# A change to a kernel

A Trainium2 kernel in raw Bass. Each change is traced through the code before it is run; then its result is given, and at the end why.

## The inputs

From the reference program:

~~~python
D_MODEL = 2048
BATCH = 1
SEQ = 256
DEPTH = 2
DEC_BATCH = 8
DEC_SEQ = 1
PAST_LEN = 2048
PAGE_SIZE = 128
N_EVEN = (DEPTH + 1) // 2
N_ODD = DEPTH // 2
HEAD_DIM = 128
H_A = D_MODEL // (2 * HEAD_DIM)
DK_A = HEAD_DIM
DV_A = HEAD_DIM
H_B = D_MODEL // (2 * HEAD_DIM)
DH_B = HEAD_DIM
MOBA_BLOCK = 256
MOBA_TOPK = 3
MOBA_QCHUNK = 16
ROT_DIM = DH_B // 4
ROPE_THETA = 500000.0
H_C = 8
DK_C = D_MODEL // H_C
DV_C = D_MODEL // H_C
RET_THETA = 10000.0
SCAN_CHUNK = 64
D_FF = 256 * ((8 * D_MODEL // 3 + 255) // 256)
CONV_W = 3
EPS = 1e-6
A_W = H_A * DK_A
B_W = H_B * DH_B
EVEN_IN = 4 * A_W + 3 * B_W
ODD_IN = 2 * H_C * DK_C + 2 * H_C * DV_C
PAGES_PER_BLOCK = MOBA_BLOCK // PAGE_SIZE
kernel_name = 'hgrn2_moba_retention_convffn_step'
_drawn_inputs = setup_inputs
def setup_inputs(seed: int = 0) -> dict:
    key = jax.random.key(seed)
    ks = jax.random.split(key, 24)
    f32 = jnp.float32
    n_pages = PAST_LEN // PAGE_SIZE
    used = DEC_BATCH * n_pages
    n_pool = used + max(1, used // 4)
    def nrm(k, shape, s):
        return jax.random.normal(k, shape, f32) * s
    perm = jax.random.permutation(ks[0], n_pool)
    page_table = perm[:used].reshape(DEC_BATCH, n_pages).astype(jnp.int32)
    return {
        'x_prompt': nrm(ks[1], (BATCH, SEQ, D_MODEL), 1.0),
        'x_sample': nrm(ks[2], (DEC_BATCH, DEC_SEQ, D_MODEL), 1.0),
        'cache_k': nrm(ks[3], (N_EVEN, n_pool, PAGE_SIZE, H_B, DH_B), 1.0),
        'cache_v': nrm(ks[4], (N_EVEN, n_pool, PAGE_SIZE, H_B, DH_B), 1.0),
        'page_table': page_table,
        'state_hgrn': nrm(ks[5], (N_EVEN, DEC_BATCH, H_A, DK_A, DV_A), 0.5),
        'state_ret': nrm(ks[6], (N_ODD, DEC_BATCH, H_C, DK_C, DV_C), 1.0),
        'state_conv': nrm(ks[7], (DEPTH, DEC_BATCH, CONV_W - 1, D_FF), 1.0),
        'norm_mix': 1.0 + nrm(ks[8], (DEPTH, D_MODEL), 0.05),
        'norm_ffn': 1.0 + nrm(ks[9], (DEPTH, D_MODEL), 0.05),
        'norm_final': 1.0 + nrm(ks[10], (D_MODEL,), 0.05),
        'w_in_even': nrm(ks[11], (N_EVEN, D_MODEL, EVEN_IN), D_MODEL ** -0.5),
        'w_out_even': nrm(ks[12], (N_EVEN, A_W + B_W, D_MODEL), (A_W + B_W) ** -0.5),
        'gn_hgrn': 1.0 + nrm(ks[13], (N_EVEN, A_W), 0.05),
        'lb_hgrn': nrm(ks[14], (N_EVEN, A_W), 0.5),
        'w_in_odd': nrm(ks[15], (N_ODD, D_MODEL, ODD_IN), D_MODEL ** -0.5),
        'w_out_odd': nrm(ks[16], (N_ODD, H_C * DV_C, D_MODEL), (H_C * DV_C) ** -0.5),
        'gn_ret': 1.0 + nrm(ks[17], (N_ODD, H_C * DV_C), 0.05),
        'w_ffn_in': nrm(ks[18], (DEPTH, D_MODEL, 2 * D_FF), D_MODEL ** -0.5),
        'conv_w': nrm(ks[19], (DEPTH, CONV_W, D_FF), CONV_W ** -0.5),
        'conv_b': nrm(ks[20], (DEPTH, D_FF), 0.01),
        'w_ffn_out': nrm(ks[21], (DEPTH, D_FF, D_MODEL), D_FF ** -0.5),
    }
def setup_inputs(seed=0):
    import zlib
    import numpy as np
    out = dict(_drawn_inputs(seed))
    spreads = {}
    factors = {'conv_b': 7.269}
    for name, (base, spread) in spreads.items():
        noise = np.random.default_rng([zlib.crc32(name.encode()), seed]).standard_normal(out[name].shape)
        drawn = base * np.exp(spread * noise) if base else spread * noise
        out[name] = jnp.asarray(drawn.astype(out[name].dtype))
    for name, factor in factors.items():
        out[name] = (out[name] * factor).astype(out[name].dtype)
    return out
~~~

## The kernel

This version passes the check below. Parts that the changes do not touch are left out, as marked.

~~~python
from contextlib import ExitStack
import numpy as np
import concourse.bass as bass
from concourse import mybir
F32 = mybir.dt.float32
F32R = mybir.dt.float32r
I32 = mybir.dt.int32
ALU = mybir.AluOpType
ACT = mybir.ActivationFunctionType
AX_X = mybir.AxisListType.X
P = 128
SEQ, DEC = 256, 8
TOK = SEQ + DEC
D_MODEL, D_FF = 2048, 5632
MT = D_MODEL // P
FT = D_FF // P
HEADS = 8
PAGES = 16
PAGE = 128
BLOCKS = 8
TOPK = 3
CHUNK = 64
NCH = SEQ // CHUNK
LEVELS = 6
EPS = 1e-6
RK = 256
SLOTS = 8
UNIT = 4 * P
BIG = 1e30
# ... lines 30 to 35 stand in the diff
V_GNH = 5 * MT
V_GNR = V_GNH + HEADS
V_CONV = V_GNR + 2 * HEADS
V_ALL = V_CONV + 2 * 4 * FT
Z_QB, Z_KB, Z_VB, Z_QA, Z_FA, Z_IA, Z_GA = (HEADS * n for n in range(7))
ZE = 7 * HEADS
Z_Q, Z_K, Z_V, Z_G = range(0, 8, 2)
ZH = 8
ZO = ZH * HEADS
class Steps:
    def __init__(self, sem, names):
        self.sem, self.names, self.K = sem, list(names), len(names)
        self.index = {n: k + 1 for k, n in enumerate(self.names)}
        assert len(self.index) == self.K
        self.next = 0
    def start(self, engine):
        engine.sem_inc(self.sem, 1)
    def one(self, name):
        assert self.names[self.next % self.K] == name, (self.names[self.next % self.K], name)
        self.next += 1
        return 1
# ... lines 57 to 60 left out
class Phase:
    def __init__(self, kind, weights, first, tiles, ktu, src, t0):
        self.kind, self.w, self.first, self.n, self.ktu, self.src, self.t0 = kind, weights, first, tiles, ktu, src, t0
        self.u0 = 4 * t0
    def end(self):
        return self.t0 + self.n
def hybrid_step(nc, x_in, vecs, conv_state, w_even_in, w_even_out, w_odd_in, w_odd_out, w_f0_in, w_f0_o0, w_f0_o1,
                w_f0_o2, w_f1_in, w_f1_o0, w_f1_o1, w_f1_o2, cache_k, cache_v, page_table, state_hgrn, state_ret,
                c_ident, c_eye8, c_eye4, c_pairs, c_eye, c_blk, c_causal, c_rope_b, c_perm, c_rope_c, c_decay, c_sdec, c_gamma,
                c_level, c_reset, y_out, kT_out, vT_out, hgrn_p_out, hgrn_s_out, ret_p_out, ret_s_out, conv_out):
    ctx = ExitStack()
    with ctx:
        def sb(name, shape, dt=F32, stack=ctx):
            return stack.enter_context(nc.sbuf_tensor(name, shape, dt))
        def sem(name):
            return ctx.enter_context(nc.semaphore(name))
        with ExitStack() as part:
            EL = sb("EL", [P, LEVELS, SEQ], F32, part)
            Sst = sb("Sst", [P, NCH, P], F32, part)
            rows8 = sb("rows8", [P, 8, P], F32, part)
            S0 = sb("S0", [P, DEC, P], F32, part)
        vm8, om = rows8[0:8, :, :], rows8[32:40, :, :].rearrange("p b e -> p (b e)")
        raw = sb("raw", [P, SLOTS, UNIT])
# ... lines 84 to 89 stand in the diff
            sm = sb("sm", [P, 384], F32, part)
            pT = sb("pT", [P, 384], F32, part)
            vtok = sb("vtok", [P, 2, P], F32, part)
            blk = sb("blk", [P, 2 * P], F32, part)
            mx2 = sb("mx2", [P, 2], F32, part)
            nmx = sb("nmx", [P, 2], F32, part)
            lsum = sb("lsum", [P, 2], F32, part)
            rl = sb("rl", [P, 2], F32, part)
        with ExitStack() as part:
            G = sb("G", [P, DEC, BLOCKS, HEADS], F32, part)
            cmp = sb("cmp", [P, DEC, BLOCKS, HEADS], F32, part)
            rank = sb("rank", [P, DEC, BLOCKS, HEADS], F32, part)
        sb("ring_space", [P, 2 * SLOTS, UNIT])
        x = sb("x", [P, MT, TOK])
        hA = (sb("hA_hi", [P, MT, TOK], F32R), sb("hA_lo", [P, MT, TOK], F32R))
        vec = sb("vec", [P, V_ALL])
        with ExitStack() as part:
            v_spare0 = sb("v_spare0", [P, HEADS * P], F32, part)
        rstd = sb("rstd", [P, TOK])
        acc = sb("acc", [P, TOK])
        sq = sb("sq", [P, TOK])
# ... lines 111 to 114 left out
        with ExitStack() as part:
            def se(name, shape, dt=F32):
                return sb(name, shape, dt, part)
# ... lines 118 to 120 left out
            with ExitStack() as sub:
# ... lines 122 to 140 left out
            with ExitStack() as sub:
# ... lines 142 to 145 left out
            with ExitStack() as sub:
# ... lines 147 to 173 left out
        with ExitStack() as part:
            def so(name, shape, dt=F32):
                return sb(name, shape, dt, part)
# ... lines 177 to 200 left out
        with ExitStack() as part:
            def sf(name, shape, dt=F32):
                return sb(name, shape, dt, part)
# ... lines 204 to 213 left out
        st = [ctx.enter_context(nc.psum_tensor(f"stream{n}", [P, 512], F32)) for n in range(2)]
        m = [ctx.enter_context(nc.psum_tensor(f"mix{n}", [P, 512], F32)) for n in range(6)]
        phases = []
        def add(kind, w, first, tiles, ktu, src):
            phases.append(Phase(kind, w, first, tiles, ktu, src, phases[-1].end() if phases else 0))
            return phases[-1]
        E_IN = add("z_even", w_even_in, 0, ZE, 4, hA)
        E_OUT = add("out_norm_hB", w_even_out, 0, MT, 4, hA)
        def ffn(w_in, w_o, last):
            a = [add("ffn_hid1", w_in, 0, 2 * CHUNKS[0], 4, hB),
# ... lines 224 to 227 left out
                 add(last, w_o[2], 0, MT, 3, hid1)]
# ... lines 229 to 242 left out
        raw_landed = [sem(f"raw_landed{n}") for n in range(SLOTS // 2)]
        hi_done, lo_done, unit_used, tile_free = sem("hi_done"), sem("lo_done"), sem("unit_used"), sem("tile_free")
# ... lines 245 to 303 left out
        def col(t):
            return vec[:, bass.ds(t, 1)]
# ... lines 306 to 311 left out
        def _(sp):
# ... lines 313 to 315 left out
            def hgrn_states():
                sp.wait_ge(lo_done, 4 * ZE)
# ... lines 318 to 337 left out
            def load_pair(p, i):
                for half in range(4):
                    n = p.ktu * P
                    row = i * 2 + (p.first + half // 2)
                    if not (isinstance(i, int) and p is phases[0] and i == 0):
                        row = row if isinstance(i, int) else sp.snap(row)
                        sp.wait_ge(lo_done, i * 8 + (p.u0 + 2 * half + 2 - SLOTS))
                        if p is E_OUT and isinstance(i, int):
                            raw_released(half)
                    src = p.w[bass.ds(row, 1), half % 2, :, :].rearrange("o p (s n) -> p (o s) n", s=2)
                    sp.dma_start(raw[:, 2 * half:2 * half + 2, 0:n], src).then_inc(raw_landed[half], 16)
            for p in phases:
                peeled = p is E_IN or p is E_OUT
                if p is E_OUT:
                    hgrn_states()
                if peeled:
                    load_pair(p, 0)
                with sp.Fori(1 if peeled else 0, p.n // 2) as i:
                    load_pair(p, i)
            for c in range(4):
                sp.wait_ge(y_ready, 4 * c + 4)
                sp.dma_start(y_out[:, 4 * c:4 * c + 4, :], x[:, 4 * c:4 * c + 4, :]).then_inc(y_stored, 16)
            sp.wait_ge(y_stored, 64)
        @block.tensor
        def _(pe):
# ... lines 363 to 369 stand in the diff
                for k in range(4):
                    pe.wait_ge(lo_done, 8 * i + (p.u0 + 4 * j + k + 1))
                    for q in range(p.ktu):
                        kt, c = k * p.ktu + q, slice(q * P, (q + 1) * P)
                        hi, lo = whi[:, 4 * j + k, c], wlo[:, 4 * j + k, c]
                        first, last = kt == 0, kt == 4 * p.ktu - 1
                        if p is E_IN and isinstance(i, int) and i == 0 and j == 0:
# ... lines 377 to 382 stand in the diff
                    ins.then_inc(unit_used, 1)
            def stream(p, a, b):
                with pe.Fori(a, b) as i:
                    for j in range(2):
                        stream_tile(p, i, j)
            def norm_sum(n):
                if n < 4:
                    pe.wait_ge(NV.sem, NV.before(MT * n))
                    pe.wait_ge(NA.sem, NA.before(MT * n))
                else:
                    pe.wait_ge(XV.sem, XV.before(MT))
                mm(m[5][:, 0:TOK], ones[:, :], acc[:, :], start=True, stop=True).then_inc(norm_summed, 1)
            def stream_under_norm(p, n):
                pe.wait_ge(NV.sem, NV.before(MT * n - 1))
                pe.wait_ge(NA.sem, NA.before(MT * n - 1))
                stream_tile(p, 0, 0, last_k=n)
                norm_sum(n)
                stream_tile(p, 0, 1)
                stream(p, 1, p.n // 2)
            def rope(first, turn0):
                for half in range(2):
                    for t in range(4):
# ... lines 405 to 407 left out
                        mm(m[t][0:32, 0:TOK], perm[:, :], ze[0:32, first + 4 * half + t, :], start=True, stop=True).then_inc(RP, 1)
            def attention_scores(h):
# ... lines 410 to 412 left out
                mm(st[1][:, 0:P], q_[:, 0:P], k_[:, 0:P], start=True, stop=False, skip_group_check=True)
                mm(st[1][:, P:384], q_[:, P:SEQ], k_[:, 0:SEQ], start=False, stop=True, skip_group_check=True)\
# ... lines 415 to 426 left out
            def attention_out(h):
                pe.wait_ge(BA.sem, BA.at("pT", h))
                mm(st[1][:, 0:SEQ], vtok[:, 0, :], pT[:, 0:SEQ], start=True, stop=False, skip_group_check=True)
                mm(st[1][:, P:SEQ], vtok[:, 1, :], pT[:, SEQ:384], start=False, stop=True, skip_group_check=True)\
                    .then_inc(BP.sem, BP.one("o"))
            def value_pages(b, first, last):
                if first == 0:
# ... lines 434 to 436 left out
                for g in range(first, last):
                    n = PAGES * b + g
                    pe.wait_ge(v_landed[n % VSLOTS], 16 * (n // VSLOTS + 1))
                    for j in range(4):
                        ins = mm(st[0][32 * j:32 * j + 8, 0:2 * P], Pb[:, g * HEADS:(g + 1) * HEADS], v_slot(n)[:, j * 2 * P:(j + 1) * 2 * P],
                                 start=(g == 0), stop=(g == PAGES - 1), tile_position=(0, 32 * j))
                    ins.then_inc(v_used, 1)
            def value_columns(b):
# ... lines 445 to 447 left out
                for h in range(HEADS):
                    ins = mm(m[5][:, SEQ + h:SEQ + h + 1], om[:, h * P:(h + 1) * P], ones[32:40, 0:1], start=(h == 0), stop=(h == HEADS - 1),
                             skip_group_check=True)
                ins.then_inc(o8_ready, 1)
            def hgrn_head(h):
# ... lines 453 to 466 left out
                for c, banks in enumerate(((0, 1), (3, 4))):
                    for l in range(LEVELS + 1):
                        s = slice(c * P, (c + 1) * P)
                        k_, q_ = (EL[:, l, s], QE[:, l, s]) if l < LEVELS else (ka[par][:, s], ze[:, Z_QA + h, s])
                        ins = mm(m[banks[l // 4]][:, (l % 4) * P:(l % 4 + 1) * P], k_, q_, start=(l % 4 == 0),
# ... lines 472 to 477 left out
                for c in range(NCH):
                    r = slice((c % 2) * CHUNK, (c % 2 + 1) * CHUNK)
                    ins = mm(m[4 - c % 2][:, (c // 2) * P:(c // 2 + 1) * P], hk[r, c // 2, :], hv[r, c // 2, :], start=(c < 2),
                             stop=(c >= NCH - 2), skip_group_check=True)
                ins.then_inc(HP.sem, HP.one("U"))
                for k, w in enumerate("ab"):
                    mm(m[1 + k][:, :], kv8[:, 0:P], vm8[:, 4 * k:4 * k + 4, :], start=True, stop=True)\
# ... lines 485 to 488 left out
                for c in range(2):
                    mm(m[5][:, c * P:(c + 1) * P], hv[:, c, :], Aatt[:, c, :], start=(c == 0), stop=False, skip_group_check=True)
                for c in range(1, NCH):
                    ins = mm(m[5][:, c * CHUNK:(c + 1) * CHUNK], Sst[:, c - 1, :], qdec[:, c * CHUNK:(c + 1) * CHUNK],
# ... lines 493 to 496 left out
                for b in range(DEC):
                    ins = mm(m[3][0:8, 0:P], qm[:, b, :], S0[:, b, :], start=(b == 0), stop=(b == DEC - 1))
# ... lines 499 to 501 left out
                mm(m[4][:, 0:8], so8[:, :], ident[0:8, 0:8], start=True, stop=True).then_inc(HP.sem, HP.one("so_turned"))
                value_pages(h, 12, 16)
                pe.wait_ge(HA.sem, HA.at("square", h))
                mm(m[0][:, 0:TOK], ones[:, :], t1[:, :], start=True, stop=True).then_inc(HP.sem, HP.one("ssum"))
                attention_out(h)
                value_columns(h)
            def retention_stage(h, par, stage):
# ... lines 509 to 516 left out
                elif stage == 1:
                    pe.wait_ge(QV.sem, QV.at("kx2", h))
                    for d in range(2):
                        mm(m[0][:, 0:SEQ], kr[:, d, 0:P], qr[:, d, 0:SEQ], start=(d == 0), stop=False, skip_group_check=True)
                    for d in range(2):
                        ins = mm(m[0][:, SEQ:384], kr[:, d, P:SEQ], qr[:, d, P:SEQ], start=False, stop=(d == 1), skip_group_check=True)
# ... lines 523 to 532 left out
                elif stage == 2:
                    pe.wait_ge(QV.sem, QV.at("att", h))
                    pe.wait_ge(QA.sem, QA.at("v_rows", h))
                    for e in range(2):
                        mm(m[3][:, e * SEQ:(e + 1) * SEQ], rv[:, 0, e * P:(e + 1) * P], aT[:, 0:SEQ], start=(e == 0),
                           stop=False, skip_group_check=True)
                        ins = mm(m[3][:, e * SEQ + P:(e + 1) * SEQ], rv[:, 1, e * P:(e + 1) * P], aT[:, SEQ:384], start=False,
# ... lines 540 to 542 left out
                    for d in range(2):
                        for s in range(2):
                            ins = mm(m[4][:, d * RK:(d + 1) * RK], rk_[:, s, d * P:(d + 1) * P], rv[:, s, :],
# ... lines 546 to 557 left out
                elif stage == 5:
                    pe.wait_ge(QA.sem, QA.at("ro3", h))
                    for e in range(2):
                        ins = mm(m[0][:, e * 8:(e + 1) * 8], ro4[:, e * P:(e + 1) * P], eye4[:, :], start=(e == 0), stop=(e == 1),
# ... lines 562 to 564 left out
                    for e in range(2):
                        ins = mm(m[1][:, 0:TOK], ones[:, :], roT[:, e, :], start=(e == 0), stop=(e == 1))
                    ins.then_inc(QP.sem, QP.one("ssum"))
                elif stage == 6:
                    pe.wait_ge(QA.sem, QA.at("square", h))
                    for e in range(2):
                        ins = mm(m[2][:, 0:TOK], ones[:, :], kr[:, e, :], start=(e == 0), stop=(e == 1))
                    ins.then_inc(QP.sem, QP.one("vsum"))
            def sample_updates(d, banks):
                for q in range(4):
                    r = slice(32 * q, 32 * q + 8)
                    mm(m[banks[q]][:, :], rkv[r, d * P:(d + 1) * P], rvm[r, :, :], start=True, stop=True, tile_position=(32 * q, 0))\
                        .then_inc(QP.sem, QP.one(f"kv{d}_{q}"))
            def sample_out(d):
                for b in range(DEC):
                    c = 32 * (b % 4)
                    ins = mm(m[3][c:c + 8, 0:RK], rqm[:, d, b, :], R0[:, d, b, :], start=(b < 4 and d == 0),
# ... lines 582 to 585 left out
            for j in range(2):
                stream_tile(E_IN, 0, j)
                if j == 0:
                    pe.wait_ge(first_squares, 4)
                    for t in range(MT):
                        ins = mm(m[5][:, 0:TOK], ones[:, :], ze[:, t, :], start=(t == 0), stop=(t == MT - 1))
                    ins.then_inc(norm_summed, 1)
            stream(E_IN, 1, 4)
            pe.wait_ge(tile_free, HEADS)
            rope(Z_QB, 0)
            pe.wait_ge(RV.sem, RV.before(HEADS))
            for h in range(HEADS):
                ins = tr(m[4 + h // 4][0:8, (h % 4) * P:(h % 4 + 1) * P], ze[:, Z_QB + h, SEQ:TOK], ident[:, :])
            ins.then_inc(q8_turned, 1)
            def spread_query():
                for k in range(2):
                    ins = mm(m[4 + k][:, :], ones[0:8, :], qm8[:, k * 512:(k + 1) * 512], start=True, stop=True)
                ins.then_inc(q_spread, 1)
            pe.wait_ge(q_picked, 1)
            spread_query()
            for j in range(2):
                stream_tile(E_IN, 4, j)
# ... lines 608 to 614 stand in the diff
                        spread_query()
            stream(E_IN, 26, 28)
            pe.wait_ge(tile_free, ZE)
            pe.wait_ge(q_copied, DEC)
            rope(Z_KB, HEADS)
            pe.wait_ge(RV.sem, RV.before(2 * HEADS))
            pe.wait_ge(s_saved, DEC)
            pe.wait_ge(SV.sem, SV.at("qk"))
            mm(m[0][:, 0:64], ones[:, :], qk[:, :, :], start=True, stop=True).then_inc(SP_.sem, SP_.one("own"))
            Sv = S[:, :, :, :].rearrange("p b (j two) h -> p b j two h", two=2)
            for k in range(2):
                ins = mm(m[1][:, :], ones[:, :], Sv[:, :, :, k, :], start=(k == 0), stop=(k == 1))
            ins.then_inc(SP_.sem, SP_.one("gates"))
            pe.wait_ge(SV.sem, SV.at("tmax"))
            tr(m[2][0:64, 0:P], mxt[:, :, :].rearrange("p b h -> p (b h)"), ident[:, :]).then_inc(SP_.sem, SP_.one("mxT"))
            pe.wait_ge(SV.sem, SV.at("diag"))
            mm(m[3][:, 0:64], ones[0:64, :], dg[:, :], start=True, stop=True).then_inc(SP_.sem, SP_.one("mxb"))
            pe.wait_ge(SV.sem, SV.at("tsum"))
            mm(m[4][:, 0:64], ones[:, :], mxt[:, :, :], start=True, stop=True).then_inc(SP_.sem, SP_.one("den"))
            pe.wait_ge(SV.sem, SV.before(1))
            for h in range(HEADS):
# ... lines 636 to 650 left out
            def project(h, s):
                stream_tile(O_IN, h * (ZH // 2) + s // 2, s % 2)
            pe.wait_ge(NV.sem, NV.before(MT * 2 - 1))
            pe.wait_ge(NA.sem, NA.before(MT * 2 - 1))
            stream_tile(O_IN, 0, 0, last_k=2)
# ... lines 656 to 672 left out
            stream(O_OUT, 0, MT // 2)
            for p in F1:
                if p.src is not hB:
                    pe.wait_ge(FV.sem, FV.before(p.need))
                if p is F1[0]:
                    stream_under_norm(p, 3)
                else:
                    stream(p, 0, p.n // 2)
            norm_sum(4)
        @block.scalar
        def _(act):
            A = nc.scalar.activation
            for steps in (NA, FA, BA, GA, HA, SA, TA, QA, IA):
                steps.start(act)
            for dst, src in consts:
                act.dma_start(dst, src).then_inc(const_landed, 16)
            def hi_tile(p, i, j):
                for k in range(4):
                    if k % 2 == 0:
                        act.wait_ge(raw_landed[2 * j + k // 2], 16 * i + 16 * (p.u0 // 8 + 1))
                    if not (isinstance(i, int) and p.u0 + 8 * i == 0):
# ... lines 694 to 699 stand in the diff
                A(tile(dst[0], t), tile(x, t), ACT.Copy, scale=col(t + g)).then_inc(NA.sem, NA.one("hi"))
            def rough_root(n):
                act.wait_ge(IV.sem, IV.at("var", n))
                A(sq[:, :], var[:, :], ACT.Ln).then_inc(IA.sem, IA.one("ln"))
                act.wait_ge(IA.sem, IA.at("ln", n))
                A(rstd[:, :], sq[:, :], ACT.Exp, scale=-0.5).then_inc(IA.sem, IA.one("rough"))
            def evac(p, i, j):
                t = 2 * i + j
                if p.kind.startswith("out_"):
                    n, g = p.norm
                    act.wait_ge(tile_free, t + (p.t0 + 1))
                    if p.kind == "out_final":
                        act.wait_ge(XV.sem, XV.before(t))
                        A(sq[:, :], tile(x, t), ACT.Square).then_inc(NFA, 1)
                    else:
                        norm_tile(n, t, g, hB if p.kind == "out_norm_hB" else hA)
                elif p.kind.startswith("ffn") and j == 0:
                    pair = i + p.pair0
                    act.wait_ge(FV.sem, FV.before(pair + FT * p.layer))
                    A(ab_s[:, :, 0:2], tile(cst, pair, 0, 2 * DEC).rearrange("p (b c) -> p b c", c=2), ACT.Copy)\
                        .then_inc(FA.sem, FA.one("history"))
                elif p.kind.startswith("ffn"):
# ... lines 722 to 725 left out
                    A(tile(cout, pair, 0, PAD), ab[:, SEQ:SEQ + PAD], ACT.Copy).then_inc(FA.sem, FA.one("new_p"))
                    A(tile(cout, pair, PAD, PAD + 2 * DEC).rearrange("p (b c) -> p b c", c=2), ab_s[:, :, 1:3], ACT.Copy)\
# ... lines 728 to 731 left out
                    A(tile(hid1[0] if p.kind == "ffn_hid1" else hA[0], i), ug[:, :], ACT.Copy).then_inc(FA.sem, FA.one("hid_hi"))
            def body(p):
                with act.Fori(0, p.n // 2 - 1) as i:
                    for j in range(2):
                        hi_tile(p, i + 1, j)
                        evac(p, i, j)
            def turn_over(p, nxt):
                for j in range(2):
                    if nxt is not None:
                        hi_tile(nxt, 0, j)
                    evac(p, p.n // 2 - 1, j)
            def attention_exp(h):
                act.wait_ge(BV.sem, BV.at("negmax", h))
                for k, (a, b) in enumerate(((0, P), (P, 384))):
                    A(sm[:, a:b], sm[:, a:b], ACT.Exp, bias=nmx[:, k:k + 1], scale=P ** -0.5, accum_out=lsum[:, k:k + 1])\
                        .then_inc(BA.sem, BA.one(f"exp{k}"))
            def attention_rows(h):
                act.wait_ge(BP.sem, BP.at("v_turned", h))
                A(vtok[:, :, :], st[1][:, 0:SEQ].rearrange("p (s e) -> p s e", s=2), ACT.Copy).then_inc(BA.sem, BA.one("v_rows"))
            def attention_weights(h):
                act.wait_ge(BP.sem, BP.at("p_turned", h))
                A(pT[:, :], st[1][:, 0:384], ACT.Copy).then_inc(BA.sem, BA.one("pT"))
            def attention_out(h):
                act.wait_ge(BP.sem, BP.at("o", h))
                A(hA[0][:, HEADS + h, 0:SEQ], st[1][:, 0:SEQ], ACT.Copy).then_inc(BA.sem, BA.one("o_hi"))
            def hgrn_gates(h, piece):
                par = h % 2
                if piece == 0:
# ... lines 760 to 762 left out
                    A(g2[:, :], g1[:, :], ACT.Exp, scale=-1.0).then_inc(GA.sem, GA.one("exp"))
                    act.wait_ge(GA.sem, GA.at("exp", h))
                    A(g1[:, :], g2[:, :], ACT.Ln, bias=1.0).then_inc(GA.sem, GA.one("ln"))
                elif piece == 1:
                    act.wait_ge(GV.sem, GV.at("mxf", h))
                    A(ka[par][:, :], g2[:, :], ACT.Exp, scale=-1.0).then_inc(GA.sem, GA.one("ka"))
# ... lines 769 to 774 left out
            def take_weights(b):
                if b:
                    act.wait_ge(v_used, PAGES * b)
                A(Pb[:, :], S[:, b, :, :].rearrange("p g h -> p (g h)"), ACT.Copy).then_inc(pb_ready, 1)
            def hgrn_head(h):
                par, more = h % 2, h + 1 < HEADS
                act.wait_ge(HP.sem, HP.at("k_turned", h))
                A(hv[:, :, :], m[2][:, 0:SEQ].rearrange("p (s e) -> p s e", s=2), ACT.Copy).then_inc(HA.sem, HA.one("v_rows"))
                A(hk[:, :, :], m[2][:, SEQ:2 * SEQ].rearrange("p (s e) -> p s e", s=2), ACT.Copy).then_inc(HA.sem, HA.one("k_rows"))
                act.wait_ge(HP.sem, HP.at("t8", h))
                A(kv8[:, :], m[5][0:8, 0:2 * P], ACT.Copy).then_inc(HA.sem, HA.one("kv8"))
# ... lines 786 to 794 left out
                A(so8[:, :], m[3][0:8, 0:P], ACT.Copy).then_inc(HA.sem, HA.one("so8"))
                A(oT[:, 0:SEQ], m[5][:, 0:SEQ], ACT.Copy).then_inc(HA.sem, HA.one("o_p"))
                attention_weights(h)
                act.wait_ge(HP.sem, HP.at("so_turned", h))
                A(oT[:, SEQ:TOK], m[4][:, 0:8], ACT.Copy).then_inc(HA.sem, HA.one("o_s"))
# ... lines 800 to 807 left out
                A(t1[:, :], t2[:, :], ACT.Exp, scale=-0.5).then_inc(HA.sem, HA.one("rough"))
                attention_out(h)
                act.wait_ge(o8_ready, h + 1)
                A(oS[:, :, h], m[5][:, SEQ:SEQ + HEADS], ACT.Copy).then_inc(v_saved, 1)
                act.wait_ge(HV.sem, HV.at("gated", h))
                A(hA[0][:, h, :], t2[:, :], ACT.Copy).then_inc(HA.sem, HA.one("o_hi"))
# ... lines 814 to 819 left out
            def retention_stage(h, par, stage, more=True):
                z = ZH * par
                if stage == 0:
# ... lines 823 to 827 left out
                    A(rv[:, :, :], m[1][:, :].rearrange("p (s e) -> p s e", s=2), ACT.Copy).then_inc(QA.sem, QA.one("v_rows"))
                elif stage == 1:
                    act.wait_ge(QP.sem, QP.at("t8", h))
                    for q in range(4):
                        A(rkv[32 * q:32 * q + 8, :], m[5][0:8, :], ACT.Copy).then_inc(QA.sem, QA.one(f"kv{q}"))
                elif stage == 2:
# ... lines 834 to 837 left out
                    A(roT[:, :, 0:SEQ], m[3][:, :].rearrange("p (e t) -> p e t", e=2), ACT.Copy).then_inc(QA.sem, QA.one("o_p"))
                    act.wait_ge(QP.sem, QP.at("sfin", h))
                    A(Sf[:, :, :], m[4][:, :].rearrange("p (d e) -> p d e", d=2), ACT.Copy).then_inc(QA.sem, QA.one("sfin"))
# ... lines 841 to 844 left out
                elif stage == 4:
                    act.wait_ge(QP.sem, QP.at("so", h))
                    for q in range(4):
                        A(ro4[32 * q:32 * q + 8, :], m[3][32 * q:32 * q + 8, 0:RK], ACT.Copy).then_inc(QA.sem, QA.one(f"ro{q}"))
# ... lines 849 to 851 left out
                elif stage == 5:
                    act.wait_ge(QP.sem, QP.at("so_turned", h))
                    A(roT[:, :, SEQ:TOK], m[0][:, 0:16].rearrange("p (e t) -> p e t", e=2), ACT.Copy).then_inc(QA.sem, QA.one("o_s"))
                    act.wait_ge(QV.sem, QV.at("oc", h))
                    A(kr[:, :, :], roT[:, :, :], ACT.Square).then_inc(QA.sem, QA.one("square"))
                elif stage == 6:
# ... lines 858 to 860 left out
                    A(qr[:, 0, :], r1[:, :], ACT.Exp, scale=-0.5).then_inc(QA.sem, QA.one("rough"))
# ... lines 862 to 864 left out
                elif stage == 7:
                    act.wait_ge(r_sf_stored, 16 * h + 16)
                    act.wait_ge(QV.sem, QV.at("gated", h))
                    A(mixed[0][:, bass.ds(h * 2, 2), :], qr[:, :, :], ACT.Copy).then_inc(QA.sem, QA.one("o_hi"))
            act.wait_ge(vec_landed, 16)
            for c in range(4):
                act.wait_ge(x_landed[c], 16)
                for t in range(4 * c, 4 * c + 4):
                    A(hA[0][:, t, :], x[:, t, :], ACT.Copy, scale=vec[:, V_MIX0 + t:V_MIX0 + t + 1]).then_inc(first_hi, 1)
                if c == 0:
                    hi_tile(E_IN, 0, 0)
            for c in range(4):
                A(ze[:, 4 * c:4 * c + 4, :], x[:, 4 * c:4 * c + 4, :], ACT.Square).then_inc(first_squares, 1)
            hi_tile(E_IN, 0, 1)
            rough_root(0)
            act.wait_ge(const_landed, 16 * N_CONST)
            def pick_query(b):
                act.wait_ge(q_spread, b)
                A(qm8[:, :], qt8[:, :], ACT.Copy, scale=eye8[:, bass.ds(b, 1)]).then_inc(q_picked, 1)
            def copy_query(b):
                act.wait_ge(q_spread, b + 1)
                act.wait_ge(k_used, PAGES * b)
                for k in range(2):
                    ins = A(qbc[:, k * 512:(k + 1) * 512], m[4 + k][:, :], ACT.Copy)
                ins.then_inc(q_copied, 1)
            for i in range(1, 5):
                for j in range(2):
                    hi_tile(E_IN, i, j)
            act.wait_ge(q8_turned, 1)
            for k in range(2):
                ins = A(qt8[:, k * 512:(k + 1) * 512], m[4 + k][0:8, :], ACT.Copy)
            ins.then_inc(q8_saved, 1)
            act.wait_ge(q8_saved, 1)
            pick_query(0)
            copy_query(0)
            with act.Fori(0, 7) as b:
# ... lines 901 to 907 stand in the diff
                    hi_tile(E_IN, i, j)
            act.wait_ge(tile_free, ZE)
            A(ze[:, Z_IA:Z_IA + HEADS, :], ze[:, Z_IA:Z_IA + HEADS, :], ACT.Silu).then_inc(gates_squashed, 1)
            A(ze[:, Z_GA:Z_GA + HEADS, :], ze[:, Z_GA:Z_GA + HEADS, :], ACT.Sigmoid).then_inc(gates_squashed, 1)
            nc.scalar.preload_act_table_set("natural_log_exp_and_others")
            act.wait_ge(unit_used, 4 * ZE)
            act.wait_ge(k_used, PAGES * DEC)
            act.wait_ge(gates_squashed, 2)
            act.wait_ge(SP_.sem, SP_.at("own"))
            A(own[:, :, :], m[0][:, 0:64].rearrange("p (h b) -> p b h", h=HEADS), ACT.Copy).then_inc(SA.sem, SA.one("own"))
            act.wait_ge(SP_.sem, SP_.at("gates"))
            A(G[:, :, :, :].rearrange("p b j h -> p (b j h)"), m[1][:, :], ACT.Copy).then_inc(SA.sem, SA.one("G"))
            hgrn_gates(0, 0)
            hgrn_gates(0, 1)
            act.wait_ge(SV.sem, SV.at("oshift"))
            A(S[:, :, :, :], S[:, :, :, :], ACT.Exp, scale=P ** -0.5).then_inc(SA.sem, SA.one("exp"))
            A(po[:, :, :], po[:, :, :], ACT.Exp, scale=P ** -0.5).then_inc(SA.sem, SA.one("oexp"))
            hgrn_gates(0, 2)
            act.wait_ge(SV.sem, SV.before(1))
            take_weights(0)
            for h in range(HEADS):
                hgrn_head(h)
            act.wait_ge(TV.sem, TV.at("sum"))
            A(hA[0][:, HEADS:MT, SEQ:TOK], oS2[:, :, :], ACT.Copy).then_inc(TA.sem, TA.one("hi"))
            act.wait_ge(kv_stored, 32)
            act.wait_ge(om_ready, 4 * DEC)
            for j in range(2):
                hi_tile(E_OUT, 0, j)
# ... lines 936 to 947 left out
            def project(h, s):
                if isinstance(h, int) and h == HEADS - 1 and s >= ZH - 2:
                    hi_tile(O_OUT, 0, s % 2)
                else:
                    hi_tile(O_IN, h * (ZH // 2) + (s // 2 + 1), s % 2)
# ... lines 953 to 964 left out
                retention_stage(HEADS - 1, 1, s, more=False)
            act.wait_ge(QV.sem, QV.before(HEADS))
            act.wait_ge(r_s0_stored, 32 * HEADS)
            act.wait_ge(r_sf_stored, 16 * HEADS)
            body(O_OUT)
            turn_over(O_OUT, F1[0])
            rough_root(3)
            for a, b in zip(F1, F1[1:] + [None]):
                if a is F1[0]:
                    act.wait_ge(cst_landed, 32)
                body(a)
                turn_over(a, b)
            rough_root(4)
        @block.vector
        def _(dve):
            v = nc.vector
            for steps in (NV, FV, RV, BV, GV, HV, SV, TV, QV, IV, XV):
                steps.start(dve)
            def lo_tile(p, i, j):
                for k in range(4):
                    dve.wait_ge(hi_done, 8 * i + (p.u0 + 4 * j + k + 1))
# ... lines 986 to 991 stand in the diff
            def norm_tile(n, t, g, dst):
                dve.wait_ge(NA.sem, t * 2 + NA.at("hi", MT * (n - 1)))
                v.scalar_tensor_tensor(out=tile(dst[1], t), in0=tile(x, t), scalar=col(t + g),
                                       in1=tile(dst[0], t).bitcast(F32), op0=ALU.mult, op1=ALU.subtract)\
                    .then_inc(NV.sem, NV.one("lo"))
                dve.wait_ge(NA.sem, t * 2 + NA.at("square", MT * (n - 1)))
                dve.wait_ge(NV.sem, t * 2 + NV.at("lo", MT * (n - 1)))
                v.tensor_tensor(acc[:, :], acc[:, :], sq[:, :], ALU.add).then_inc(NV.sem, NV.one("sum"))
            def norm_factor(n):
                dve.wait_ge(norm_summed, n + 1)
                v.tensor_scalar(var[:, :], m[5][:, 0:TOK], 1.0 / D_MODEL, EPS, ALU.mult, ALU.add).then_inc(IV.sem, IV.one("var"))
            def refine(root, square, a, b, count, steps, turn):
                v.scalar_tensor_tensor(out=a, in0=square, scalar=-0.5, in1=root, op0=ALU.mult, op1=ALU.mult)\
                    .then_inc(count.sem, count.one(steps[0]))
                dve.wait_ge(count.sem, count.at(steps[0], turn))
                v.tensor_tensor(b, a, root, ALU.mult).then_inc(count.sem, count.one(steps[1]))
                dve.wait_ge(count.sem, count.at(steps[1], turn))
                v.scalar_tensor_tensor(out=root, in0=b, scalar=1.5, in1=root, op0=ALU.add, op1=ALU.mult)\
                    .then_inc(count.sem, count.one(steps[2]))
            def norm_root(n):
                dve.wait_ge(IA.sem, IA.at("rough", n))
                refine(rstd[:, :], var[:, :], sq[:, :], root_tmp[:, :], IV, ("n1", "n2", "rstd"), n)
                dve.wait_ge(IV.sem, IV.at("rstd", n))
            def evac(p, i, j):
                t = 2 * i + j
                if not p.kind.startswith("ffn") or j == 0:
                    dve.wait_ge(unit_used, 4 * t + (p.u0 + 4))
                bank = st[j]
                if p.kind.startswith("z_"):
                    v.tensor_tensor(tile(ze if p.kind == "z_even" else zo, t), bank[:, 0:TOK], rstd[:, :], ALU.mult)\
                        .then_inc(tile_free, 1)
                elif p.kind.startswith("out"):
                    v.tensor_tensor(tile(x, t), bank[:, 0:TOK], tile(x, t), ALU.add).then_inc(tile_free, 1)
# ... lines 1025 to 1032 left out
                elif j == 0:
# ... lines 1034 to 1037 left out
                    v.tensor_tensor(ab[:, PAD:PAD + SEQ], bank[:, 0:SEQ], rstd[:, 0:SEQ], ALU.mult)\
                        .then_inc(FV.sem, FV.one("a_prompt"))
                    v.tensor_tensor(ab_s[:, :, 2], bank[:, SEQ:TOK], rstd[:, SEQ:TOK], ALU.mult).then_inc(tile_free, 1)
                    dve.wait_ge(FA.sem, FA.at("history", turn))
                    dve.wait_ge(tile_free, 2 * i + (p.t0 + 1))
                    v.tensor_scalar(cv1[:, :], ab[:, 0:CONV_OUT], col(pair + w), col(pair + (w + 3 * FT)), ALU.mult, ALU.add)\
                        .then_inc(FV.sem, FV.one("c1"))
                    dve.wait_ge(FV.sem, FV.at("c1", turn))
                    v.scalar_tensor_tensor(out=cv2[:, :], in0=ab[:, 1:1 + CONV_OUT], scalar=col(pair + (w + FT)), in1=cv1[:, :],
                                           op0=ALU.mult, op1=ALU.add).then_inc(FV.sem, FV.one("c2"))
                    dve.wait_ge(FV.sem, FV.at("c2", turn))
                    v.scalar_tensor_tensor(out=cv1[:, :], in0=ab[:, 2:2 + CONV_OUT], scalar=col(pair + (w + 2 * FT)), in1=cv2[:, :],
                                           op0=ALU.mult, op1=ALU.add).then_inc(FV.sem, FV.one("c3"))
                else:
                    pair = i + p.pair0
                    turn = pair + FT * p.layer
                    dve.wait_ge(unit_used, 4 * t + (p.u0 + 4))
                    v.tensor_tensor(bt[:, :], bank[:, 0:TOK], rstd[:, :], ALU.mult).then_inc(tile_free, 1)
# ... lines 1056 to 1070 left out
            def body(p):
                with dve.Fori(0, p.n // 2 - 1) as i:
                    for j in range(2):
                        lo_tile(p, i + 1, j)
                        evac(p, i, j)
            def turn_over(p, nxt):
                for j in range(2):
                    if nxt is not None:
                        lo_tile(nxt, 0, j)
                    evac(p, p.n // 2 - 1, j)
            def rope(first, turn0):
                with dve.Fori(0, 2) as half:
                    for t in range(4):
                        n = half * 4 + (turn0 + t)
                        z_ = ze[0:32, bass.ds(half * 4 + (first + t), 1), :].rearrange("p o n -> p (o n)")
# ... lines 1086 to 1215 left out
            def select_blocks():
# ... lines 1217 to 1219 left out
                last = "rank0"
                for i in range(BLOCKS):
                    dve.wait_ge(SV.sem, SV.at(last))
                    if i > 0:
                        v.tensor_tensor(cmp[:, :, 0:i, :], G[:, :, i:i + 1, :].to_broadcast([P, DEC, i, HEADS]), G[:, :, 0:i, :],
                                        ALU.is_gt).then_inc(SV.sem, SV.one(f"gt{i}"))
                        last = f"gt{i}"
                    if i < BLOCKS - 1:
# ... lines 1228 to 1230 left out
                        last = f"ge{i}"
                    dve.wait_ge(SV.sem, SV.at(last))
# ... lines 1233 to 1237 left out
                    last = f"add{i}"
                dve.wait_ge(SV.sem, SV.at(last))
# ... lines 1240 to 1274 left out
            def retention_stage(h, par, stage):
                z = ZH * par
                if stage == 0:
                    for w, first, dst, s in (("q", z + Z_Q, qr, 1.0), ("k", z + Z_K, kr, RK ** -0.5)):
                        x1, x2 = zo[:, first, :], zo[:, first + 1, :]
# ... lines 1280 to 1310 left out
                elif stage in (2, 3):
                    dve.wait_ge(r_s0_landed, 32 * h + 32)
                    d = stage - 2
                    for q, bank in enumerate(((1, 2, 5, 0), (1, 2, 5, 4))[d]):
                        dve.wait_ge(QP.sem, QP.at(f"kv{d}_{q}", h))
                        v.scalar_tensor_tensor(out=R0[:, d, 2 * q:2 * q + 2, :], in0=R0[:, d, 2 * q:2 * q + 2, :],
                                               scalar=gam[:, bass.ds(h, 1)], in1=m[bank][:, :].rearrange("p (b e) -> p b e", b=2),
# ... lines 1318 to 1329 left out
                elif stage == 7:
                    dve.wait_ge(QV.sem, QV.at("rstd", h))
                    for e in range(2):
                        ins = v.scalar_tensor_tensor(out=roT[:, e, :], in0=roT[:, e, :], scalar=col(h * 2 + (V_GNR + e)), in1=qr[:, 0, :],
# ... lines 1334 to 1338 left out
                    v.tensor_tensor(mixed[1][:, bass.ds(h * 2, 2), :], qr[:, :, :], mixed[0][:, bass.ds(h * 2, 2), :].bitcast(F32),
                                    ALU.subtract).then_inc(QV.sem, QV.one("o_lo"))
            v.memset(ones[:, :], 1.0).then_inc(consts_set, 1)
            for t in range(MT):
                dve.wait_ge(first_hi, t + 1)
                v.scalar_tensor_tensor(out=hA[1][:, t, :], in0=x[:, t, :], scalar=vec[:, V_MIX0 + t:V_MIX0 + t + 1],
                                       in1=hA[0][:, t, :].bitcast(F32), op0=ALU.mult, op1=ALU.subtract).then_inc(first_lo, 1)
                if t == 3:
                    lo_tile(E_IN, 0, 0)
            lo_tile(E_IN, 0, 1)
            norm_factor(0)
            norm_root(0)
            with dve.Fori(0, 4) as i:
                for j in range(2):
                    lo_tile(E_IN, i + 1, j)
                    evac(E_IN, i, j)
            dve.wait_ge(const_landed, 16 * N_CONST)
            dve.wait_ge(tile_free, HEADS)
            rope(Z_QB, 0)
            share = (3, 3, 3, 3, 2, 2)
            with dve.Fori(0, 7) as b:
# ... lines 1360 to 1366 stand in the diff
                        g += 1
                save_scores(b)
            dve.wait_ge(q_copied, DEC)
            for n in range(4):
                lo_tile(E_IN, 26 + n // 2, n % 2)
                evac(E_IN, 25 + n // 2, n % 2)
                for g in range(4 * n, 4 * n + 4):
                    score_page(DEC - 1, g)
            turn_over(E_IN, None)
            save_scores(DEC - 1)
            dve.wait_ge(tile_free, ZE)
            rope(Z_KB, HEADS)
            dve.wait_ge(RV.sem, RV.before(2 * HEADS))
            v.tensor_tensor(qk[:, :, :], ze[:, Z_QB:Z_QB + HEADS, SEQ:TOK], ze[:, Z_KB:Z_KB + HEADS, SEQ:TOK], ALU.mult)\
                .then_inc(SV.sem, SV.one("qk"))
            v.tensor_copy(vs[:, :, :], ze[:, Z_VB:Z_VB + HEADS, SEQ:TOK]).then_inc(SV.sem, SV.one("vs"))
            dve.wait_ge(SV.sem, SV.at("vs"))
            dve.wait_ge(unit_used, 4 * ZE)
            dve.wait_ge(hc_landed, 48)
            dve.wait_ge(gates_squashed, 2)
            select_blocks()
# ... lines 1388 to 1406 left out
            for j in range(2):
                lo_tile(E_OUT, 0, j)
# ... lines 1409 to 1423 left out
            def project(h, par, s):
                if isinstance(h, int) and h == HEADS - 1 and s >= ZH - 2:
                    lo_tile(O_OUT, 0, s % 2)
                else:
                    lo_tile(O_IN, h * (ZH // 2) + (s // 2 + 1), s % 2)
                dve.wait_ge(unit_used, 4 * ZH * h + (O_IN.u0 + 4 * s + 4))
                v.tensor_tensor(zo[:, ZH * par + s, :], st[s % 2][:, 0:TOK], rstd[:, :], ALU.mult).then_inc(tile_free, 1)
            dve.wait_ge(unit_used, 4 * F0[-1].end())
# ... lines 1432 to 1463 left out
            with dve.Fori(0, MT) as t:
                v.scalar_tensor_tensor(out=tile(x, t), in0=tile(x, t), scalar=col(t + V_FINAL), in1=rstd[:, :],
                                       op0=ALU.mult, op1=ALU.mult).then_inc(y_ready, 1)
        @block.gpsimd
        def _(pool):
            pool.dma_start(pt[:, :], page_table).then_inc(pt_landed, 16)
            pool.wait_ge(pt_landed, 16)
            def load_page(cache, ring, b, g, landed, used, first):
                page = pool.snap(pool.value_load(pt[0:1, bass.ds(b * PAGES + g, 1)], min_val=0, max_val=cache.shape[0] - 1))
                if not first:
# ... lines 1474 to 1485 left out
            pool.wait_ge(unit_used, 4 * ZE)
            pool.wait_ge(lo_done, 4 * ZE)
# ... lines 1488 to 1505 left out
            pool.wait_ge(unit_used, 4 * F0[-1].end())
# ... lines 1507 to 1578 left out
    A, B = 4 * HEADS * P, HEADS * P
# ... lines 1580 to 1618 left out
~~~

## The check

Each version is built for the chip and then run in the instruction-level simulator with its race detector on. The run must end, and the outputs must be finite and agree with the reference within bounds. A version can fail by a data race, a semaphore race, a deadlock, NaN or inf, wrong values, a read of memory that it has not written, or a refusal by the build. The simulator fills memory that was never written with NaN and refuses most reads of bytes that still belong to an earlier tile. The race detector takes semaphore waits and drains, with what follows from them, as order. Queue order serves between TensorE's matmuls and transposes, except in the row-tile case below; on another engine it does not order a compute instruction's write after an earlier compute instruction's read, whatever the distance. It also counts as data races, when nothing orders them, two engines on one PSUM bank and 32-partition quadrant, reads included; two matmuls from different row tiles of one tiling mode into one bank and quadrant; and two Pool instructions in which different Q7 cores both read or both write the same 16 partitions, the cores being counted from each operand's start partition. A wait on an engine's compute instruction covers its earlier compute instructions. Most reads of SBUF or PSUM bytes last written under another tensor's name are refused, padding included.

## Change 1, to the kernel above

~~~diff
--- before.py
+++ after.py
@@ -30,6 +30,7 @@
 CHUNKS = (16, 16, 12)
 PAD = 2
 VSLOTS = 7
+WHOLE = (1, 5)
 CONV_COLS = PAD + SEQ + 3 * DEC
 CONV_OUT = CONV_COLS - 2
 V_MIX0, V_FFN0, V_MIX1, V_FFN1, V_FINAL = (MT * n for n in range(5))
@@ -84,6 +85,8 @@
         with ExitStack() as part:
             whi = sb("whi", [P, SLOTS, UNIT], F32R, part)
             wlo = sb("wlo", [P, SLOTS, UNIT], F32R, part)
+        with ExitStack() as part:
+            wgain = sb("wgain", [P, SLOTS, UNIT], F32, part)
         with ExitStack() as part:
             QE = sb("QE", [P, LEVELS, SEQ], F32, part)
             vring = sb("vring", [P, VSLOTS - 2, HEADS * P], F32, part)
@@ -363,7 +366,7 @@
             mm, tr = nc.tensor.matmul, nc.tensor.transpose
             for steps in (BP, HP, SP_, QP):
                 steps.start(pe)
-            def stream_tile(p, i, j, last_k=None):
+            def stream_tile(p, i, j, last_k=None, whole=False):
                 bank = st[j][:, 0:TOK]
                 if not (isinstance(i, int) and p.t0 + 2 * i + j < 2):
                     pe.wait_ge(tile_free, 2 * i + (p.t0 + j - 1))
@@ -377,6 +380,9 @@
                             pe.wait_ge(first_lo, kt + 1)
                         if last_k is not None and last:
                             pe.wait_ge(NV.sem, NV.at("lo", MT * last_k - 1))
+                        if whole:
+                            ins = mm(bank, wgain[:, 4 * j + k, c], x[:, kt, :], start=first, stop=last)
+                            continue
                         mm(bank, hi, p.src[0][:, kt, :], start=first, stop=False)
                         mm(bank, hi, p.src[1][:, kt, :], start=False, stop=False)
                         ins = mm(bank, lo, p.src[0][:, kt, :], start=False, stop=last)
@@ -608,7 +614,7 @@
             with pe.Fori(0, 7) as b:
                 for c in range(3):
                     for j in range(2):
-                        stream_tile(E_IN, b * 3 + (5 + c), j)
+                        stream_tile(E_IN, b * 3 + (5 + c), j, whole=2 * c + j in WHOLE)
                     if c == 1:
                         pe.wait_ge(q_picked, b + 2)
                         pe.wait_ge(q_copied, b + 1)
@@ -694,6 +700,15 @@
                         act.wait_ge(unit_used, 8 * i + (p.u0 + 4 * j + k + 1 - SLOTS))
                     n = p.ktu * P
                     A(whi[:, 4 * j + k, 0:n], raw[:, 4 * j + k, 0:n], ACT.Copy).then_inc(hi_done, 1)
+            def gain_tile(p, i, j):
+                for k in range(4):
+                    if k % 2 == 0:
+                        act.wait_ge(raw_landed[2 * j + k // 2], 16 * i + 16 * (p.u0 // 8 + 1))
+                    act.wait_ge(unit_used, 8 * i + (p.u0 + 4 * j + k + 1 - SLOTS))
+                    for q in range(4):
+                        c = slice(q * P, (q + 1) * P)
+                        ins = A(wgain[:, 4 * j + k, c], raw[:, 4 * j + k, c], ACT.Copy, scale=col(V_MIX0 + 4 * k + q))
+                    ins.then_inc(hi_done, 1)
             def norm_tile(n, t, g, dst):
                 act.wait_ge(NV.sem, t * 2 + NV.before(MT * (n - 1)))
                 A(sq[:, :], tile(x, t), ACT.Square).then_inc(NA.sem, NA.one("square"))
@@ -901,7 +916,10 @@
                 pick_query(b + 1)
                 for c in range(3):
                     for j in range(2):
-                        hi_tile(E_IN, b * 3 + (5 + c), j)
+                        if 2 * c + j in WHOLE:
+                            gain_tile(E_IN, b * 3 + (5 + c), j)
+                        else:
+                            hi_tile(E_IN, b * 3 + (5 + c), j)
                 copy_query(b + 1)
             for i in (26, 27):
                 for j in range(2):
@@ -986,6 +1004,10 @@
                     n = p.ktu * P
                     v.tensor_tensor(wlo[:, 4 * j + k, 0:n], raw[:, 4 * j + k, 0:n], whi[:, 4 * j + k, 0:n].bitcast(F32),
                                     ALU.subtract).then_inc(lo_done, 1)
+            def pass_tile(p, i, j):
+                dve.wait_ge(hi_done, 8 * i + (p.u0 + 4 * j + 4))
+                dve.wait_ge(lo_done, 8 * i + (p.u0 + 4 * j))
+                dve.sem_inc(lo_done, 4)
             def clear_sum(n):
                 dve.wait_ge(norm_summed, n)
                 v.memset(acc[:, :], 0.0).then_inc(acc_cleared, 1)
@@ -1360,7 +1382,10 @@
                 g = 0
                 dve.wait_ge(q_copied, b + 1)
                 for n, k in enumerate(share):
-                    lo_tile(E_IN, b * 3 + (5 + n // 2), n % 2)
+                    if n in WHOLE:
+                        pass_tile(E_IN, b * 3 + (5 + n // 2), n % 2)
+                    else:
+                        lo_tile(E_IN, b * 3 + (5 + n // 2), n % 2)
                     evac(E_IN, b * 3 + (4 + n // 2), n % 2)
                     for _ in range(k):
                         score_page(b, g)
~~~

### Trace

1. The diff in order.
- `WHOLE = (1, 5)`: a constant naming two of the six tiles in each trip of the seven-trip loop.
- `wgain`: SBUF F32 [128, 8, 512], in its own `ExitStack` after the `whi`/`wlo` one.
- `stream_tile(..., whole=False)`: with `whole`, one F32 matmul per `kt` from `wgain` and `x` into `st[j]`.
- PE loop: passes `whole=2 * c + j in WHOLE`.
- `gain_tile` on ACT: reads `raw` and `vec`, writes `wgain`; waits `raw_landed`, `unit_used`; increments `hi_done`.
- `pass_tile` on DVE: waits `hi_done`, `lo_done`; adds 4 to `lo_done`.
- ACT and DVE loops choose the new helper by the same index.

2. Where does `wgain` lie? The `with` holding `whi` and `wlo` closes before `wgain` is allocated, and `wgain`'s own `with` closes before QE's. `whi` is 8*512*4 = 16384 bytes per partition, and so is `wgain`. Both start at the point after `raw`, so `wgain` covers exactly `whi`, slot for slot. `ring_space` later reserves 2*8*512*4 = 32768 bytes, covering both `whi` and `wlo`. The permanent total does not grow, and the new name is an alias of the hi ring.

3. Which tiles are whole? PE and ACT use 2c+j: 1 is c=0, j=1 and 5 is c=2, j=1. DVE uses n with `5 + n // 2` and `n % 2`: n=1 gives (+0, 1), n=5 gives (+2, 1). All agree. For b=0: i=5 and i=7, j=1; b=3: i=14 and 16; b=6: i=23 and 25. Always slots 4 to 7. Tiles 26 and 27 use the ordinary path.

4. Is every byte read through `wgain` last written through `wgain`? For k, ACT writes four slices of 128 columns into slot 4+k, all 512 columns. PE reads `wgain[:, 4 * j + k, c]`, the same four slices. The next user of slot 4 is tile (6,1), whose `hi_tile` writes 0:512 as `whi`, with DVE and PE then reading it as `whi`. E_IN has ktu=4, so no columns keep the old name. Later phases with ktu=3 write and read 0:384. The overlay names QE, `vring`, G and the rest belong to the stages after E_IN, which is where their printed uses stand.

5. Can ACT overwrite a slot still in use? Tile (5,1), k=0: `unit_used >= 8*5 + 4 + 0 + 1 - 8 = 37`. Unit 37 is tile (4,1) k=0, the slot's previous PE reader. PE had waited `lo_done >= 37` before that, so DVE's read of `whi` is covered as well. After a whole tile, `hi_tile` at (6,1) waits `unit_used >= 48+4+1-8 = 45`, the first whole unit of (5,1). Last whole tile, i=25: units 205 to 208, slots released to (26,1) by waits 205 to 208. Both directions are ordered.

6. Does `unit_used` still advance once per k? The `continue` leaves only the inner q iteration with `ins` bound to the new matmul; `ins.then_inc(unit_used, 1)` stands outside the q loop. Four increments per tile, each on the last of its four matmuls. TensorE matmuls complete in program order, as the Trainium skill's TensorE page states, so the count covers the earlier three.

7. `hi_done`: only the fourth ACTIVATE of a k increments. A wait on an engine instruction covers earlier ones, by the check's rule. Four increments per tile match `hi_tile`. `pass_tile` for (5,1) waits 40+4+4 = 48, exactly the end of that tile.

8. `lo_done`: could the sequencer's `sem_inc` overtake the DVE subtractions before it? The PSUM page of the Trainium skill warns that a sequencer-only increment is not a completion signal for earlier engine instructions. At (5,1) the wait is `lo_done >= 44`: pairs 0 to 4 give 40 and (5,0) gives 4. At (7,1) it is 60: 40 + 16 + 4. At (25,1) it is 204. Every earlier `lo_tile` increment has landed before 4 is added, and following `lo_tile` instructions are issued afterwards. A threshold such as 45 can be reached only by this one addition. No ambiguity is left.

9. Does anything depend on `lo_done` covering more? PE waits `lo_done >= 45..48` for (5,1) and reads `wgain`; the chain is ACT writes, `hi_done` 48, DVE, `lo_done`, PE. SP reloads `raw` for pair 6 when `lo_done >= 48 + 2*half + 2 - 8`, that is 46 for half 2 and 48 for half 3. Both follow the +4, which followed all ACT reads of the four raw units. PSUM bank reuse rests separately on `tile_free`, still incremented by `evac`. `evac` itself waits `unit_used`.

10. Is there a cycle? `pass_tile` (5,1) precedes `evac(E_IN, 4, 1)` on DVE. It needs ACT units 45 to 48, which need `unit_used` 37 to 40 from PE tile (4,1). PE tile (4,1) needs `tile_free >= 2*4+1-1 = 8`: tiles 0 to 7 evacuated. DVE evacuated (3,1), tile 7, in the earlier loop. So it proceeds, and `evac` of tile 9 needs the same `unit_used` 40. Old `lo_tile` also waited 48 at its last k. At i=7 with b=0, ACT's `copy_query(1)` comes after the c loop, as before, so that order is untouched.

11. Are the values right? The old product uses hi and lo of x times the norm gain. The new one is sum over rows of (raw*gain)*x. For unit k, slice q, the contraction tile is kt = 4k+q and the scale is `col(V_MIX0 + 4 * k + q)` with V_MIX0 = 0, one value per partition of that tile. k=3, q=3 gives column 15 and kt=15. The row factor `rstd` is still applied in `evac`. Products are F32 instead of a three-term split, so accuracy does not suffer.

12. Is `x` intact and visible to PE? PE's first tile waited `first_lo` through 16, and those DVE instructions followed ACT and the x loads. Printed writers of `x` are the `out` evacuations, which wait on `unit_used` beyond E_IN. `vec` was awaited by ACT before its first scaling.

13. Legality: stationary [128,128], moving [128,264], output [128,264] F32 in one bank; both inputs F32, like the `ones`/`acc` matmul. `start` at kt 0 and `stop` at kt 15 cover one group, with no mix of element types. ACT takes SBUF input and a [128,1] scale, the form `norm_tile` uses. `sem_inc` with 4 differs from the printed 1 only in amount; the Trainium skill does not say that a compute increment must be 1.

14. Forecast: no fault found. The riskiest access is ACT rewriting the aliased ring slot as `wgain`, closed by `act.wait_ge(unit_used, ...)`; the riskiest count is the bare `sem_inc`, closed by `dve.wait_ge(lo_done, 8 * i + (p.u0 + 4 * j))`. The version should pass.

Verdict before the run: it passes the check (chance of passing: 87 in 100).

### Result

The version passed the check. It also gave the right result on a Trainium2 chip.

## Why change 1 passed

A near version failed with a semaphore race:

~~~text
SemaphoreRace: DVE (I-10904) increments semaphore 114:lo_done from 44 to 48 and is not ordered after SP (I-17918)'s wait for it >= 42, which can be met by DVE (I-10841) (incremented it to 41), DVE (I-10845) (incremented it to 42) and also by this update: on hardware the wait may pass after either.
~~~

From that version to this one:

~~~diff
--- before.py
+++ after.py
@@ -1007,4 +1007,5 @@
             def pass_tile(p, i, j):
                 dve.wait_ge(hi_done, 8 * i + (p.u0 + 4 * j + 4))
+                dve.wait_ge(lo_done, 8 * i + (p.u0 + 4 * j))
                 dve.sem_inc(lo_done, 4)
             def clear_sum(n):
~~~

`lo_done` has two kinds of DVE increment. `lo_tile` attaches +1 to each subtraction, while `pass_tile` adds 4 with the bare `dve.sem_inc(lo_done, 4)`. The Trainium skill's PSUM page states that a sequencer-only increment waits only for dispatch of earlier engine instructions, so it is no completion signal.

`dve.wait_ge(hi_done, ...)` shows that ACT has finished, not the DVE subtractions. The line that orders them is `dve.wait_ge(lo_done, 8 * i + (p.u0 + 4 * j))`. For tile (5,1) it demands 44: 40 from pairs 0 to 4 and 4 from tile (5,0).

The near version lacks only this line. Its message names I-10904 going from 44 to 48, and the SP wait for 42. That wait is `load_pair` for pair 6, half 0: 48 + 2 - 8 = 42. I-10841 and I-10845, reaching 41 and 42, fit the first two subtractions of tile (5,0). With the +4 early, 40 could become 44 and release raw units 0 and 1 while those subtractions still read them. The ordering rule comes from the page; the ambiguity rule comes from the message.

The trace in hindsight. The forecast was right. Step 8 decided it: it asked whether the bare increment could overtake the subtractions, and its values 44, 60 and 204 recount correctly. The near run confirms that the doubt was real.

Step 12 is false in "Printed writers of `x` are the `out` evacuations": the last DVE loop also writes `out=tile(x, t)` under `y_ready`. It is the last loop printed for DVE and stands after the layers, so the conclusion survives.

Step 9 tested only halves 2 and 3 (46 and 48); the near race is met at half 0 (42). Step 4 rested partly on left-out lines for the overlay names. Step 13 is false in "does not say that a compute increment must be 1": the skill's main page lists, under its key constraints, that compute semaphores increment by 1. The passing run shows that the bare `sem_inc` of 4 is accepted here, and it settles the alias and accuracy questions.

To carry over. When a bare `sem_inc` replaces completion increments on a shared semaphore, check that a wait (such as one for that semaphore's full earlier count) or an explicit drain orders it after the earlier increments, or that the increment is ordered after each wait that a smaller count meets. Test every other engine's threshold below the new total, including those for the preceding tile.
